# A change to a kernel

A Trainium2 kernel in raw Bass. Each change is traced through the code before it is run; then its result is given, and at the end why.

## The inputs

From the reference program:

~~~python
D_MODEL = 1024
BATCH = 1
SEQ = 256
DEPTH = 1
N_META = 16
BLOCK = 128
LEAD_PAD = BLOCK - N_META
SB_HEAD_DIM = 64
SB_WIDTH = D_MODEL // 2
SB_HEADS = SB_WIDTH // SB_HEAD_DIM
HG_HEAD_DIM = 128
HG_WIDTH = D_MODEL - SB_WIDTH
HG_HEADS = HG_WIDTH // HG_HEAD_DIM
MIX_WIDTH = SB_WIDTH + HG_WIDTH
IN_SPLITS = [SB_WIDTH, SB_WIDTH, SB_WIDTH, HG_WIDTH, HG_WIDTH, HG_WIDTH, HG_WIDTH]
IN_PROJ_WIDTH = sum(IN_SPLITS)
N_GROUPS = 4
EXPERTS_PER_GROUP = 8
N_EXPERTS = N_GROUPS * EXPERTS_PER_GROUP
TOP_K_IN_GROUP = 2
EXPERT_FF = D_MODEL // 2
MOE_BLOCK = 128
EPS = 1e-6
DEPTH_2 = 2
N_MEM = 256
HEAD_DIM = 64
MAIN_W = 3 * D_MODEL // 4
N_HEADS = MAIN_W // HEAD_DIM
MEM_HEADS = 4
MEM_W = D_MODEL - MAIN_W
MEM_HEAD_DIM = MEM_W // MEM_HEADS
MIX_W = MAIN_W + MEM_W
NSA_KV_HEADS = 1
NSA_KV_W = NSA_KV_HEADS * HEAD_DIM
CMP_LEN = 32
CMP_STRIDE = 16
CMP_HIDDEN = 4 * HEAD_DIM
SLC_BLOCK = 64
SLC_TOPK = 16
WINDOW = 512
NSA_Q_CHUNK = 64
FORCE_SCORE = 1.0e4
MOBA_BLOCK = 256
def setup_inputs(seed=0):
    out = dict(first_inputs(seed))
    for name, value in second_inputs(seed + 1).items():
        if name != "x":
            out[name + "_2"] = value
    return out
def setup_inputs(seed=0):
    import zlib
    import numpy as np
    out = dict(_drawn_inputs(seed))
    spreads = {}
    factors = {'hg_gain': 3.282,
     'g_ffn': 2.777,
     'b_router_group': 7.214,
     'b_router_expert': 6.059,
     'g_final': 2.701,
     'a_cmp_pe_k_2': 8.0,
     'a_cmp_w1_k_2': 3.085,
     'a_cmp_w2_k_2': 3.262,
     'a_cmp_pe_v_2': 6.098,
     'a_w_mem_kv_2': 2.828,
     'b_w_mem_kv_2': 2.88,
     'ffn_conv_b_2': 8.0}
    for name, (base, spread) in spreads.items():
        noise = np.random.default_rng([zlib.crc32(name.encode()), seed]).standard_normal(out[name].shape)
        drawn = base * np.exp(spread * noise) if base else spread * noise
        out[name] = jnp.asarray(drawn.astype(out[name].dtype))
    for name, factor in factors.items():
        out[name] = (out[name] * factor).astype(out[name].dtype)
    return out
~~~

## The kernel

This version passes the check below. Parts that the changes do not touch are left out, as marked.

~~~python
from contextlib import ExitStack
import concourse.bass as bass
import numpy as np
from concourse import mybir
F32 = mybir.dt.float32
BF16 = mybir.dt.bfloat16
U8 = mybir.dt.uint8
I32 = mybir.dt.int32
ALU = mybir.AluOpType
ACT = mybir.ActivationFunctionType
AX = mybir.AxisListType
P = 128
T = 256
TB = T // P
D = 1024
KT = D // P
META = 16
S1 = META + T
UNIT = 4096
RING = 6
HALF = 512
# ... lines 22 to 24 left out
EXPERTS = GROUPS * PER_GROUP
# ... lines 26 to 28 left out
MEM = 256
MEM_PAIRS = 2
SCALE = HD ** -0.5
CMP_LEN, CMP_STRIDE, CMP_HID = 32, 16, 256
N_CMP = (T - CMP_LEN) // CMP_STRIDE + 1
CMP_PAD = 16
BUCKETS, MAX_DIST = 32, 128
D_FF = 2816
# ... lines 37 to 44 left out
DUOS = EXPERTS // 2
# ... lines 46 to 48 left out
LAST_QUAD = DUOS // 2 - 2
SPARES = 4
# ... lines 51 to 54 left out
ARENA = 17340
DMA_SCRATCH = 8192
SCRATCH = 5
LOGITS = 8
# ... lines 59 to 69 left out
def bucket_table():
    def rows(dist):
# ... lines 72 to 81 left out
def ring_units():
    order = [("w_in", c) for c in (4, 3, 0, 1, 2)] + [("scratch", 0), ("w_in", 5), ("w_in", 6), ("w_out", 0), ("w_out", 1)]
# ... lines 84 to 91 stand in the diff
    start = len(order)
# ... lines 93 to 97 left out
    for i, key in enumerate(late):
# ... lines 99 to 103 left out
class Jobs:
    def __init__(self, banks):
        self.jobs, self.at, self.banks = [], {}, banks
    def add(self, name, engine, n):
        self.at[name] = len(self.jobs)
        self.jobs += [engine] * n
    def add_part(self, name, i, engine):
        self.at[name, i] = len(self.jobs)
        self.jobs.append(engine)
    def number(self, name, i=0):
        return self.at[name, i] if (name, i) in self.at else self.at[name] + i
    def bank(self, name, i=0):
        return self.number(name, i) % self.banks
# ... lines 117 to 124 left out
def beside(i):
    return {0: [("hgi", 0)], 2: [("hgi", 1)], 4: [("hgi", 2)], 5: [("hgis", 0)], 6: [("s0", 0), ("s1", 0), ("hgg", 0)], 7: [("ohg", 0)],
            9: [("hgg", 1)], 10: [("ohg", 1)]}.get(i, [])
# ... lines 128 to 141 stand in the diff
    return [("b_qm", 0), ("b_k", 0), ("step", 0), ("b_q", 0), ("step", 1), ("b_v", 0), ("step", 2), ("b_v", 1), ("step", 3), ("step", 4),
# ... lines 143 to 145 left out
def plan_jobs():
# ... lines 147 to 151 left out
    for what, i in first_block_order():
# ... lines 153 to 161 left out
        for what, part in beside(i):
            j.add_part(what, part, emptier(what, part))
    for what, part in last_rows():
        j.add_part(what, part, emptier(what, part))
    def add_normed(name):
        for tb in range(TB):
            j.add_part(name, 2 * tb, "A")
            if tb == 0:
# ... lines 170 to 179 stand in the diff
            for part in range(2):
                j.add_part(what, part, "V" if what == "cmp_l" else "A")
        elif what not in ("step", "summed", "last"):
# ... lines 183 to 186 left out
    for what, i in second_attention():
# ... lines 188 to 192 left out
def attention_units():
    units = []
    for layer in range(2):
# ... lines 196 to 202 left out
        memory = [(layer, "mem", pair, tb, 2 * pair) for pair in range(MEM_PAIRS) for tb in range(TB)]
        units += memory + main
    return units
def build(nc, x, meta_tokens, lb_logits, g_mix, w_in, sb_gain, hg_gain, w_out, g_ffn, w_router_group,
# ... lines 207 to 211 left out
    units, first_unit = ring_units()
    jobs = plan_jobs()
    att = attention_units()
    with ExitStack() as ctx:
        def sb(name, shape, dt=F32):
            return ctx.enter_context(nc.sbuf_tensor(name, shape, dt))
        def sem(name):
            return ctx.enter_context(nc.semaphore(name))
        bank = [ctx.enter_context(nc.psum_tensor(f"bank{i}", [P, HALF], F32)) for i in range(8)]
        ring = sb("ring", [P, RING, UNIT])
        X = sb("X", [P, TB, D])
        R = sb("R", [P, TB, D])
        wide_rows = sb("wide_rows", [P, KT * S1 + 2 * D])
        XT = wide_rows[:, 0:KT * S1].rearrange("p (k t) -> p k t", t=S1)
        rowvec = wide_rows[:, KT * S1:].rearrange("p (a d) -> p a d", d=D)
        arena_and_mem = sb("arena", [P, ARENA + UNIT // 2])
        arena = arena_and_mem[:, 0:ARENA]
        mem_kv = arena_and_mem[:, ARENA:].rearrange("p (a b c) -> p a b c", b=2, c=MEM)
        km, vm = [mem_kv[:, i] for i in range(2)], [mem_kv[:, 2 + i] for i in range(2)]
        ident = sb("ident", [P, P])
# ... lines 232 to 237 left out
        tri = sb("tri", [P, P])
# ... lines 239 to 242 left out
        w_router = sb("w_router", [P, KT, 36])
# ... lines 244 to 284 left out
        scratch = ring[:, SCRATCH, :]
        sbq = scratch[:, 0:4 * T].rearrange("p (a b) -> p a b", b=T)
        sbmask = scratch[:, 4 * T:4 * T + 2 * S1].rearrange("p (a b) -> p a b", b=S1)
# ... lines 288 to 296 stand in the diff
        dist_sb = arena[0:BUCKETS + 1, at_hgi:at_hgi + DIST_REV + DIST_FWD]
# ... lines 298 to 340 left out
        h_sums = [mem_kv[:, i].rearrange("p a b -> p (a b)").rearrange("p (s t) -> p s t", t=P) for i in (0, 2)] + [
            ab[2].rearrange("p (s t) -> p s t", t=P)]
# ... lines 343 to 353 stand in the diff
        squared, squares_read = sem("squared"), sem("squares_read")
# ... lines 355 to 361 left out
        job_done = sem("job_done")
# ... lines 363 to 374 left out
        moe = {k: sem(f"moe_{k}") for k in ("picks", "gathered", "taken", "gate_up", "silu", "hidden", "turned",
                                            "turned_copied", "down", "row", "extra_known", "gated", "combined")}
# ... lines 377 to 387 left out
        ln_done, normed = sem("ln_done"), sem("normed")
# ... lines 389 to 398 left out
        half_unit = UNIT // 2
# ... lines 400 to 404 left out
        x_half = X[:, :, :].rearrange("p b d -> p (b d)")
        w_at = {}
# ... lines 407 to 413 stand in the diff
            return 32 if units[n][0][:-1] == "ffn_in" else 16
        def use_count(n):
            return sum(arrivals(m) for m in range(n % RING, n + 1, RING))
        emptied = {"A": emptied_a, "V": emptied_v}
        def to_fill(pe, name, i=0):
            n = jobs.number(name, i)
            if n >= jobs.banks:
                engine, count = jobs.emptied(n - jobs.banks)
                pe.wait_ge(emptied[engine], count)
            return bank[n % jobs.banks]
        def filled(engine, name, i=0):
# ... lines 425 to 427 left out
        def wait_emptied(engine, name, i=0):
            who, count = jobs.emptied(jobs.number(name, i))
            engine.wait_ge(emptied[who], count)
        def wait_weights(pe, key):
            n = w_at[key]
            pe.wait_ge(landed[n % RING], use_count(n))
            return ring[:, n % RING, :]
# ... lines 435 to 447 left out
        for u, key in enumerate(att):
# ... lines 449 to 486 left out
        def weights_landed(engine, layer, what, j):
            n = ffn_at(layer, what, j)
            engine.wait_ge(landed[n % RING], use_count(n))
        head_parts = ((SB_HEADS, SB_D, 30), (HG_HEADS, P, 38))
        block = ctx.enter_context(nc.Block())
        @block.sync
# ... lines 493 to 500 stand in the diff
                "cmp_k": lambda c: kmaj(a_cmp_w1_k_2[0]),
                "cmp_v": lambda c: kmaj(a_cmp_w1_v_2[0]),
                "a_out": lambda c: kmaj(a_w_out_2[0, :, c * HALF:(c + 1) * HALF]),
                "kv": lambda c: kmaj(shared_w_kv_2[:, c * HALF:(c + 1) * HALF]),
                "b_in": lambda c: kmaj(b_w_in_2[0, :, c * HALF:(c + 1) * HALF]),
                "b_out": lambda c: kmaj(b_w_out_2[0, :, c * HALF:(c + 1) * HALF]),
# ... lines 507 to 518 stand in the diff
            for c, job in ((0, ("b_q", 1)), (1, ("b_q", 2))):
                last_job["b_in", c] = job
            for c in range(2):
                for w in ("a_out", "b_out"):
                    last_job[w, c] = (w, 2 + c)
            def wait_read(n):
# ... lines 525 to 532 stand in the diff
                    sp.wait_ge(job_done, jobs.number(*last_job[what, c]) + 1)
                elif what == "moe":
                    sp.wait_ge(moe["down" if c >= 4 else "gate_up"], 2 * (DUOS - 1 if c < SPARES else DUOS))
# ... lines 536 to 543 left out
            def load(n):
                what, c = units[n]
                if arrivals(n) == 0:
# ... lines 547 to 555 stand in the diff
                    for h in range(2):
                        sp.dma_start(dst[:, :, h, :], w[:, :, h, c * 256:(c + 1) * 256]).then_inc(landed[n % RING], 16)
                    return
                elif what[:-1] == "ffn_out":
                    rows = slice(c * 4 * P, min((c + 1) * 4 * P, D_FF))
                    src = kmaj(ffn_w_out_2[int(what[-1]), rows, :])
                    dst = slot(n, src.shape[1], src.shape[2])
                elif what == "moe":
                    name, half = FIRST_DUO[c]
                    dst = ring[:, n % RING, :].rearrange("p (r m) -> p r m", r=2)
                    src = experts[name][0].rearrange("e (p k) n -> p e (k n)", p=P)[:, 0:2, half * half_unit:(half + 1) * half_unit]
                else:
                    src = simple[what](c)
                    dst = slot(n, src.shape[1], src.shape[2])
                sp.dma_start(dst, src).then_inc(landed[n % RING], 16)
# ... lines 571 to 576 left out
            def next_unit(u, pair, spared):
                dst, arrived = place_of(u, spared)
                src = expert(u, pair)
                sp.dma_start(dst if isinstance(pair, int) else dst.rearrange("p (e m) -> p e m", e=1), src).then_inc(arrived, 16)
            def used_up(u, pairs):
                sp.wait_ge(moe["down" if u >= 4 else "gate_up"], pairs * 2)
# ... lines 583 to 605 left out
            base = first_unit["moe"]
# ... lines 607 to 618 left out
            sp.wait_ge(job_done, jobs.number("router", 1) + 1)
# ... lines 620 to 622 left out
            sp.dma_start(x_half, expert(4, 1, slice(0, half_unit))).then_inc(x_in, 16)
# ... lines 624 to 627 left out
            for u, (name, half) in enumerate(FIRST_DUO[:SPARES]):
                sp.wait_ge(moe["down" if name == "down" else "gate_up"], half + 1)
                next_unit(u, 2, False)
# ... lines 631 to 645 stand in the diff
            even_pair(LAST_QUAD, range(SPARES))
            sp.wait_ge(moe["extra_known"], 1)
            more = sp.value_load(extra[0:1, 0:1], min_val=0, max_val=PASSES - 1)
            with sp.If(more > 0):
                for u in range(6):
                    n = base + u
                    sp.wait_ge(landed[n % RING], use_count(n) - (0 if u < SPARES else 32))
                with sp.Fori(0, more) as p:
                    with sp.Fori(0, DUOS) as i:
                        sp.wait_ge(ov["done"], p * DUOS + i + 1)
# ... lines 656 to 658 left out
                sp.wait_ge(ov["done"], more * DUOS + 1)
                for u in range(6):
                    sp.dma_start(ring[:, (base + u) % RING, :], expert(u, DUOS - 2 if u < SPARES else DUOS - 3)).then_inc(ov_back, 16)
            even_pair(LAST_QUAD, range(SPARES, 6))
            for units_of, pairs, upper_in in (((0, 1, 2, 3), DUOS - 2, last_upper_in), ((4, 5), DUOS - 1, last_down_in)):
                for half in range(2):
                    for u in units_of:
                        used_up(u, pairs)
# ... lines 667 to 673 stand in the diff
            for i, (tb, cut) in enumerate(((0, slice(0, D)), (1, slice(0, HALF)), (1, slice(HALF, D)))):
                sp.wait_ge(ln_done, 8 + i)
                sp.dma_start(out[0, tb * P:(tb + 1) * P, cut], X[:, tb, cut]).then_inc(stored, 16)
            sp.wait_ge(stored, 16 * 3)
        @block.tensor
        def _(pe):
            def transposes(name, i, pairs):
                out_bank = to_fill(pe, name, i)
                for (rows, at, n), src in pairs:
                    last = pe.transpose(out_bank[0:rows, at:at + n], src, ident[0:n, 0:n])
                last.then_inc(job_done, 1)
            def product(dst, pairs):
                for k, (lhsT, rhs) in enumerate(pairs):
                    last = pe.matmul(dst, lhsT, rhs, start=k == 0, stop=k == len(pairs) - 1)
                return last
            def keep_awake(n, at):
                for _ in range(n):
                    pe.matmul(bank[at][:, :], zeros[:, 0:P], zeros[:, :], start=True, stop=True)
# ... lines 692 to 695 left out
            def turn_block(name, tb, ahead):
# ... lines 697 to 714 stand in the diff
                for r in range(2):
# ... lines 716 to 735 left out
            def distances(i):
                at, n = ((0, DIST_REV), (DIST_REV, DIST_FWD))[i]
                pe.wait_ge(dist_ready, 1)
# ... lines 739 to 760 stand in the diff
                w = w_in_unit(c)
                b = to_fill(pe, name, i)
                for r in range(1 if wide else 2):
                    m, n, src = (i, S1, slice(0, S1)) if wide else (2 * i + r, T, slice(META, S1))
                    last = product(b[:, r * T:r * T + n], [(w[:, k, m * P:(m + 1) * P], XT[:, k, src]) for k in range(KT)])
                last.then_inc(job_done, 1)
            def rows_job(name, i, c):
                w = w_in_unit(c)
                b = to_fill(pe, name, i)
                if i < 2:
                    at = META + i * P
                    product(b[:, :], [(XT[:, k, at:at + P], w[:, k, :]) for k in range(KT)]).then_inc(job_done, 1)
# ... lines 773 to 1070 left out
            def moe_down(e, i, first=False):
                for half in range(2):
# ... lines 1073 to 1078 left out
                    else:
                        arrived(e, "down", half, i)
                        w = of_pair(e or "first", "down", half)
                    outputs(e, half, w).then_inc(moe["down"], 1)
# ... lines 1083 to 1095 stand in the diff
                moe_gate_up(2, 1, i)
                moe_turn(2, i)
                moe_down(2, i)
# ... lines 1099 to 1104 left out
            moe_turn(0, 0)
# ... lines 1106 to 1112 stand in the diff
            more = pe.value_load(extra[0:1, 0:1], min_val=0, max_val=PASSES - 1)
            with pe.If(more > 0):
                with pe.Fori(0, more) as p:
                    with pe.Fori(0, DUOS // 2) as i:
                        pe.wait_ge(ov["picks"], p + 1)
                        pe.wait_ge(ov["done"], p * DUOS + i * 2 + 1)
                        gather(i, ov["gathered"]).then_inc(ov["gathered"], 1)
                        pe.wait_ge(ov["taken"], p * (DUOS // 2) + i + 1)
                        for r in range(2):
                            pe.wait_ge(ov["loaded"], p * (96 * DUOS) + i * 192 + 96 * (r + 1))
# ... lines 1123 to 1125 left out
                            pe.wait_ge(ov["gated"], p * (DUOS // 2) + i + 1)
# ... lines 1127 to 1136 left out
                pe.wait_ge(ov["taken"], more * (DUOS // 2) + 1)
                pe.wait_ge(ov["gated"], more * (DUOS // 2) + 1)
# ... lines 1139 to 1148 left out
            keep_awake(2, 0)
            moe_down(e, 0)
# ... lines 1151 to 1159 stand in the diff
                    _, kind, pair, tb, h = att[u]
# ... lines 1161 to 1171 left out
                def scores(together):
# ... lines 1173 to 1178 stand in the diff
                    before = together[0] - 1
# ... lines 1180 to 1204 left out
                def value_parts(u, seg):
# ... lines 1206 to 1209 left out
                    pairs = []
# ... lines 1211 to 1228 left out
                def values(together):
                    kind = att[together[0]][1]
                    if kind == "moba":
                        wait_emptied(pe, "b_v", 1 if att[together[0]][2] < 2 else 3)
# ... lines 1233 to 1240 stand in the diff
                        if first:
                            pe.wait_ge(at_oc, g)
                    if kind == "nsa":
                        sides = []
                        for u in together:
                            dst, pairs = value_parts(u, 0)
# ... lines 1247 to 1253 left out
                def step(i):
# ... lines 1255 to 1260 left out
                        trans(older[-1])
# ... lines 1262 to 1268 stand in the diff
                if c not in wa:
                    wa[c] = wait_weights(pe, ("a_in", c))[:, 0:KT * (A_CUTS[c + 1] - A_CUTS[c])].rearrange("p (k n) -> p k n", k=KT)
                return lambda k: wa[c][:, k, at - A_CUTS[c]:at - A_CUTS[c] + n]
# ... lines 1272 to 1276 left out
            def tiles(name, job, w_of_tiles):
                b = to_fill(pe, name, job)
# ... lines 1279 to 1289 stand in the diff
                    twice(b, T, a_cols(1024 if i else 832, 64)).then_inc(job_done, 1)
# ... lines 1291 to 1295 left out
            def compressed(what):
                if what == "cmp_h":
                    pe.wait_ge(cmp_in, 1)
                    wc = [wait_weights(pe, (key, 0)).rearrange("p (j n) -> p j n", n=CMP_HID) for key in ("cmp_k", "cmp_v")]
# ... lines 1300 to 1305 left out
                elif what == "cmp_hT":
                    wait_emptied(pe, "cmp_h")
                    for kv in range(2):
                        b = to_fill(pe, "cmp_hT", kv)
                        rows = slice(32 * kv, 32 * kv + N_CMP)
# ... lines 1311 to 1351 left out
            for what, i in first_attention():
# ... lines 1353 to 1357 left out
                elif what == "last":
                    for job in range(4):
# ... lines 1360 to 1368 stand in the diff
                def up_sums(u, i, at, weights, columns):
# ... lines 1370 to 1377 left out
                def summed(rows, i):
                    return lambda k: rows[:, i, k * P:(k + 1) * P]
                def first_columns(u, j):
                    weights_landed(pe, layer, "in", u // 2)
                    up_sums(u, j, 0, as_loaded(u, 0, j), turned(j, 0))
                def up(u):
# ... lines 1384 to 1406 left out
                    up_sums(u, 1, 1, summed(s, 3), turned(1, 1)).then_inc(ph["tile"], 1)
                def down(p, which):
# ... lines 1409 to 1414 left out
                def pair_summed(p):
                    if p < 2:
                        pe.wait_ge(ph["h_sums"], p + 1)
# ... lines 1418 to 1445 stand in the diff
                    if p % 2 == 0:
                        weights_landed(pe, layer, "out", p // 2)
                    pe.wait_ge(ph["hidden"], 2 * p + 2)
                    if p == 0:
                        pe.wait_ge(ph["summed"], FFT - 3)
# ... lines 1451 to 1453 left out
                        pe.wait_ge(ph["summed"], FFT - 1)
# ... lines 1455 to 1551 left out
        def _(act):
            step = chained(act, act_step)
            def empty(name, i, *moves):
                b = filled(act, name, i)
                for dst, src, func in moves:
                    last = act.activation(dst, src(b), func)
                last.then_inc(emptied_a, 1)
# ... lines 1559 to 1701 left out
            mixed_squares(1, 1)
# ... lines 1703 to 1711 stand in the diff
            def empty_normed(name, gain, bias, k_norm=None):
                if k_norm is not None:
                    norm_root(k_norm, 0)
                for tb in range(TB):
                    for j in range(2 - tb):
                        b = filled(act, name, 2 * tb + j)
                        for r in range(4):
                            k = 4 * j + r
                            dst, src = XT[:, k, tb * P:(tb + 1) * P], b[:, r * P:(r + 1) * P]
                            if bias is None:
                                last = act.activation(dst, src, ACT.Copy, scale=gain[:, k:k + 1])
                            else:
                                last = act.activation(dst, src, ACT.Identity, scale=cols[:, gain + k:gain + k + 1],
                                                      bias=cols[:, bias + k:bias + k + 1])
# ... lines 1726 to 1733 stand in the diff
            act.activation(sm(240, 2), sm(240, 2), ACT.Exp).then_inc(router_exp, 1)
# ... lines 1735 to 1743 left out
            def moe_turned(e, i, first=False):
                act.wait_ge(moe["turned"], i * 2 + (e + 1))
# ... lines 1746 to 1760 stand in the diff
# ... lines 1761 to 1769 left out
            moe_quad(LAST_QUAD)
# ... lines 1771 to 1778 stand in the diff
                for n, signal in ((0, y_squared), (1, sq_ready)):
                    act.activation(R[:, tb, n * HALF:(n + 1) * HALF], bank[4 + 2 * tb + n][:, :], ACT.Square,
                                   accum_out=sm(604 + 2 * tb + n, 1)).then_inc(signal, 1)
# ... lines 1782 to 1789 stand in the diff
            empty_normed("xTa", cols[:, PACK["g_final"][0]:PACK["g_final"][0] + KT], None)
# ... lines 1791 to 1812 left out
            def first_other(what, i):
# ... lines 1814 to 1847 left out
                elif what == "a_qm":
                    empty("a_qm", 0, (qmT[:, :, :], pair, ACT.Copy))
# ... lines 1850 to 1857 stand in the diff
# ... lines 1858 to 1860 left out
            def ffn(layer):
# ... lines 1862 to 1864 left out
                def keep_first(u):
                    act.wait_ge(ph["tile"], u + 1)
                    if u >= 2:
                        act.wait_ge(ph["summed"], u - 1)
                    act.activation(ab[u % 2][:, 0:P], up_banks[layer][u % 4][0][:, 0:P], ACT.Copy).then_inc(ph["kept"], 1)
                def tap(u):
                    act.wait_ge(ph["summed"], u + 1)
# ... lines 1872 to 2227 left out
            def moe_quad(i, first=False, rows_taken=False):
                if not rows_taken:
                    moe_row(0, i, first)
                moe_hidden(1, i, first)
                moe_taken(1, i)
                moe_gated(1, i)
                moe_row(1, i, first)
                moe_hidden(2, i)
# ... lines 2236 to 2425 left out
                def add(tb, n):
                    b = filled(dve, name, 2 * tb + n)
                    if (name, tb, n) == ("b_out", 1, 1):
                        dve.wait_ge(last_out, 1)
                    v = X[:, tb, n * HALF:(n + 1) * HALF]
                    count_emptied(stt(v, v, ALPHA, b[:, :], ALU.mult, ALU.add))
                    emptied_self()
                return add
            def add_y(name):
                first = phase_sems[name]["first"]
# ... lines 2436 to 2440 left out
                def add(tb, n):
                    if (tb, n) == (0, 0):
                        dve.wait_ge(phase_sems[name]["kept"], FFT + 1)
                        stt(rows(0, 0), rows(0, 0), ALPHA, product(1), ALU.mult, ALU.add)
                        dve.wait_ge(first, 2)
                        step(tt(u2, u2, product(6), ALU.add))
                        stt(rows(0, 1), rows(0, 1), ALPHA, u2, ALU.mult, ALU.add)
                        step(stt(both, both, ALPHA, halves(u2), ALU.mult, ALU.add))
                        dve.wait_ge(first, 3)
                        tt(rows(0, 1), rows(0, 1), product(5), ALU.add)
                        tt(rows(1, 1), rows(1, 1), product(5), ALU.add)
                        dve.wait_ge(first, 4)
                        step(tt(rows(0, 0), rows(0, 0), product(2), ALU.add))
                    elif (tb, n) == (0, 1):
                        dve.wait_ge(first, 5)
                        step(tt(rows(0, 1), rows(0, 1), product(3), ALU.add))
                    elif (tb, n) == (1, 1):
                        dve.wait_ge(first, 6)
                        step(tt(both, both, halves(product(7)), ALU.add))
                    else:
                        dve.wait_ge(first, 7)
                        step(tt(rows(1, 0), rows(1, 0), product(4), ALU.add))
# ... lines 2463 to 2543 left out
        def _(pool):
# ... lines 2545 to 2591 left out
            def gated_norm(tb):
                wait_emptied(pool, "ohg", tb)
                rows = R[:, tb, HALF:2 * HALF]
# ... lines 2595 to 2599 left out
                pool.tensor_tensor(rows, rows, hgg[:, tb, :], ALU.mult).then_inc(gated_normed, 1)
# ... lines 2601 to 2605 left out
            pool.wait_ge(job_done, jobs.number("mT1", 1) + 1)
# ... lines 2607 to 2610 left out
            def load_rowvec(*vectors):
# ... lines 2612 to 2617 stand in the diff
            for t in (pc, vz, hidT):
# ... lines 2619 to 2701 left out
~~~

## The check

Each version is built for the chip and then run in the instruction-level simulator with its race detector on. The run must end, and the outputs must be finite and agree with the reference within bounds. A version can fail by a data race, a semaphore race, a deadlock, NaN or inf, wrong values, a read of memory that it has not written, or a refusal by the build. The simulator fills memory that was never written with NaN and refuses most reads of bytes that still belong to an earlier tile.

## Change 1, to the kernel above

~~~diff
--- before.py
+++ after.py
@@ -84,8 +84,8 @@
     first = {"moe": len(order)}
     order += [("moe", u) for u in range(len(DUO_UNITS))]
     first["second"] = len(order)
-    order += [("mem", 0), ("mem_kv_a", 0), ("a_in", 0), ("a_in", 1), ("a_in", 2), ("cmp_k", 0)]
-    order += [("mem", 1), ("a_out", 0), ("cmp_v", 0), ("mem_kv_b", 0), ("a_out", 1)]
+    order += [("a_in", 0), ("a_in", 1), ("a_in", 2), ("cmp_k", 0), ("cmp_v", 0), ("free", 5)]
+    order += [("a_out", 0), ("free", 1), ("free", 2), ("a_out", 1), ("free", 4)]
     def ffn(layer):
         first[f"ffn{layer}"] = len(order)
         order.extend([(f"ffn_in{layer}", j) for j in range(STEPS_F)] + [(f"ffn_out{layer}", j) for j in range((STEPS_F + 1) // 2)])
@@ -128,14 +128,12 @@
 def last_rows():
     return [("mT0", 0), ("mT0", 1), ("w_out0", 0), ("mT1", 0), ("mT1", 1), ("w_out0", 1), ("x2T0", 0), ("w_out1", 0), ("x2T0", 1),
             ("w_out1", 1), ("x2T1", 0), ("x2T1", 1), ("router", 0), ("router", 1), ("cbT", 0)]
-def between(name, tb):
-    return {("xTa", 0): [("mem_a", 0)], ("xTa", 1): [("mem_a", 1)], ("xTf0", 0): [("mem_b", 2)], ("xTf0", 1): [("mem_b", 3)]}.get((name, tb), [])
 def emptier(what, i):
     return "V" if what in ("s1", "w_out0", "w_out1", "router") or (what, i) == ("x2T1", 1) else "A"
 def first_attention():
-    return [("a_q", 0), ("a_kv", 0), ("a_q", 1), ("a_q", 2), ("a_kv", 1), ("cmp_h", 0), ("a_qm", 0), ("cmp_hT", 0), ("step", 0),
-            ("a_v", 0), ("cmp_kv", 0), ("step", 1), ("mem_a", 2), ("cmp_l", 0), ("mem_a", 3), ("step", 2), ("mem_b", 0), ("step", 3),
-            ("step", 4), ("mem_b", 1), ("step", 5), ("cmp_pT", 0), ("step", 6), ("summed", 6), ("step", 7), ("step", 8), ("summed", 7),
+    return [("a_qm", 0), ("a_kv", 0), ("step", 0), ("a_q", 0), ("step", 1), ("cmp_h", 0), ("a_kv", 1), ("cmp_hT", 0), ("step", 2),
+            ("a_q", 1), ("cmp_kv", 0), ("step", 3), ("a_q", 2), ("cmp_l", 0), ("step", 4), ("a_v", 0), ("step", 5), ("cmp_pT", 0),
+            ("step", 6), ("summed", 6), ("step", 7), ("step", 8), ("summed", 7),
             ("step", 9), ("step", 10), ("summed", 0), ("step", 11), ("step", 12), ("summed", 1), ("step", 13), ("step", 14), ("step", 15),
             ("summed", 2), ("step", 16), ("step", 17), ("summed", 3), ("step", 18), ("step", 19), ("last", 0)]
 def second_attention():
@@ -170,10 +168,7 @@
                 j.add_part(name, 1, "A")
             else:
                 j.add(name + "_last", "V", 1)
-            for what, part in between(name, tb):
-                j.add_part(what, part, "A")
     j.add("pos", "V", 1)
-    j.add("memT", "A", 4)
     add_normed("xTa")
     for what, i in first_attention():
         if what in ("cmp_hT", "cmp_l", "cmp_pT"):
@@ -288,9 +283,7 @@
         at_zm = 4 * T + 2 * S1
         zm = [scratch[:, at_zm + i * S1:at_zm + (i + 1) * S1] for i in range(3)]
         wTs = [scratch[:, at_zm + 3 * S1 + i * 3 * P:at_zm + 3 * S1 + (i + 1) * 3 * P] for i in range(2)]
-        mem_slot = [n for n, key in enumerate(units) if key == ("mem", 0)][0] % RING
-        mem_rows = ring[:, mem_slot, 0:TB * D].rearrange("p (b d) -> p b d", d=D)
-        memT = ring[:, mem_slot, TB * D:TB * D + KT * MEM].rearrange("p (k t) -> p k t", t=MEM)
+        memT = [X[:, k % 2, k // 2 * MEM:(k // 2 + 1) * MEM] for k in range(KT)]
         vflat = rowvec[:, :, :].rearrange("p a b -> p (a b)")
         sbv = vflat[:, 0:3 * HALF].rearrange("p (a b) -> p a b", b=HALF)
         kT_rows = vflat[:, 3 * HALF:4 * HALF]
@@ -343,11 +336,16 @@
         by_dist = nc.dram_tensor("by_dist", [HEADS, DIST_REV + DIST_FWD], F32).ap()
         by_token = nc.dram_tensor("by_token", [HEADS, P, T], F32).ap()
         by_block = nc.dram_tensor("by_block", [HEADS, CMP_PAD, T], F32).ap()
+        by_memory = nc.dram_tensor("by_memory", [P, UNIT // 2], F32).ap()
+        mem_stage = [(0, MEM, w_router[:, :, :].rearrange("p k n -> p (k n)")[:, 0:MEM]), (MEM, P, tri[:, :]),
+                     (MEM + P, P, wide_rows[:, 0:P])]
         expanded = sem("expanded")
         spare_in = [sem(f"spare_in{i}") for i in range(SPARES)]
         last_upper_in, last_down_in = sem("last_upper_in"), sem("last_down_in")
         landed = [sem(f"landed{i}") for i in range(RING)]
-        in_x, in_mem, in_small, in_dist = sem("in_x"), sem("in_mem"), sem("in_small"), sem("in_dist")
+        in_x, in_small, in_dist = sem("in_x"), sem("in_small"), sem("in_dist")
+        mem_in, mem_weights_in, mem_turned, mem_kept = sem("mem_in"), sem("mem_weights_in"), sem("mem_turned"), sem("mem_kept")
+        mem_made, mem_staged, mem_stored, mem_back = sem("mem_made"), sem("mem_staged"), sem("mem_stored"), sem("mem_back")
         in_pack, in_pack1 = sem("in_pack"), sem("in_pack1")
         head_ms, head_root = sem("head_ms"), sem("head_root")
         gated_normed, stick_rows = sem("gated_normed"), sem("stick_rows")
@@ -407,7 +405,7 @@
         for n, key in enumerate(units):
             w_at[key] = n
         def arrivals(n):
-            if units[n] == ("mem", 1) or units[n][0] in ("scratch", "none"):
+            if units[n][0] in ("scratch", "none", "free"):
                 return 0
             if units[n][0] == "moe":
                 return 16 * (DUOS // 2 if units[n][1] < SPARES else DUOS)
@@ -493,8 +491,6 @@
         def _(sp):
             kmaj = lambda w: w.rearrange("(k p) n -> p k n", p=P)
             simple = {
-                "mem_kv_a": lambda c: kmaj(a_w_mem_kv_2[0]),
-                "mem_kv_b": lambda c: kmaj(b_w_mem_kv_2[0]),
                 "w_in": lambda c: kmaj(w_in[0, :, c * HALF:(c + 1) * HALF]),
                 "w_out": lambda c: kmaj(w_out[0, :, c * HALF:(c + 1) * HALF]),
                 "a_in": lambda c: kmaj(a_w_in_2[0, :, A_CUTS[c]:A_CUTS[c + 1]]),
@@ -507,12 +503,12 @@
             }
             def slot(n, a, b):
                 return ring[:, n % RING, 0:a * b].rearrange("p (a b) -> p a b", b=b)
-            last_job = {("mem_kv_a", 0): ("mem_a", 3), ("mem_kv_b", 0): ("mem_b", 3), ("mem", 1): ("mem_b", 3),
+            last_job = {("free", 1): ("a_q", 2), ("free", 2): ("a_v", 0), ("free", 4): ("cmp_h", 0),
                         ("w_out", 0): ("w_out1", 0), ("w_out", 1): ("w_out1", 1), ("cmp_k", 0): ("cmp_h", 0), ("cmp_v", 0): ("cmp_h", 0)}
             for c, job in ((4, ("hgf", 3)), (3, ("hgq", 1)), (5, ("hgi", 2)), (6, ("hgg", 1)), (0, ("sbq", 1)),
                            (1, ("sbk", 3)), (2, ("sbv", 2))):
                 last_job["w_in", c] = job
-            for c, job in ((0, ("a_q", 1)), (1, ("a_kv", 1)), (2, ("a_v", 0))):
+            for c, job in ((0, ("a_q", 1)), (1, ("a_q", 2)), (2, ("a_v", 0))):
                 last_job["a_in", c] = job
             for c, job in ((0, ("b_k", 1)), (1, ("b_k", 2)), (2, ("b_v", 3))):
                 last_job["kv", c] = job
@@ -525,8 +521,8 @@
                 what, c = units[n]
                 if what == "scratch":
                     sp.wait_ge(wT_used, 2 * SB_HEADS)
-                elif (what, c) == ("mem", 0):
-                    return
+                elif (what, c) == ("free", 5):
+                    sp.wait_ge(moe["down"], 2 * DUOS)
                 elif (what, c) == ("b_out", 1):
                     sp.wait_ge(last_out, 1)
                 elif (what, c) in last_job:
@@ -547,9 +543,6 @@
                     return
                 if n >= RING:
                     wait_read(n - RING)
-                if what == "mem":
-                    sp.dma_start(mem_rows, mem_2[0].rearrange("(b p) d -> p b d", p=P)).then_inc(landed[n % RING], 16)
-                    return
                 if what[:-1] == "ffn_in":
                     w = ffn_w_in_2[int(what[-1])].rearrange("(k p) (h n) -> p k h n", p=P, h=2)
                     dst = ring[:, n % RING, :].rearrange("p (k h n) -> p k h n", h=2, n=256)
@@ -631,15 +624,27 @@
             for u in range(SPARES, 6):
                 used_up(u, 2)
                 next_unit(u, 2, False)
-            def odd_pair(i):
+            sp.dma_start(X[:, :, :], mem_2[0].rearrange("(b p) d -> p b d", p=P)).then_inc(mem_in, 16)
+            def mem_weights(layer, i):
+                used_up(0, i * 2 + 1)
+                src = kmaj((a_w_mem_kv_2, b_w_mem_kv_2)[layer][0])
+                sp.dma_start(slot(base, src.shape[1], src.shape[2]), src).then_inc(mem_weights_in, 16)
+            def odd_pair(i, memory=None):
                 for u in range(6):
+                    if u == SPARES and memory is not None:
+                        mem_weights(memory, i)
                     used_up(u, i * 2 + (0 if u < SPARES else 1))
                     next_unit(u, i * 2 + 1, u < SPARES)
             def even_pair(i, of=range(6)):
                 for u in of:
                     used_up(u, i * 2 + (1 if u < SPARES else 2))
                     next_unit(u, i * 2 + 2, False)
-            with sp.Fori(1, LAST_QUAD) as i:
+            for layer in range(2):
+                odd_pair(1 + layer, memory=layer)
+                even_pair(1 + layer, (1, 2, 3))
+                sp.wait_ge(mem_made, 2 * layer + 2)
+                even_pair(1 + layer, (0, 4, 5))
+            with sp.Fori(3, LAST_QUAD) as i:
                 odd_pair(i)
                 even_pair(i)
             odd_pair(LAST_QUAD)
@@ -667,7 +672,12 @@
                         dst, arrived = place_of(u, u < SPARES)
                         sp.dma_start(dst[:, part_of(half)], expert(u, DUOS - 1, part_of(half))).then_inc(upper_in if half else arrived, 16)
             second = first_unit["second"]
-            for u in (0, 1, 2, 3, 4, 5, 8, 9, 10, 7):
+            for u in (2, 1, 0):
+                load(second + u)
+            used_up(1, DUOS)
+            sp.wait_ge(mem_stored, 16 * 3 * 4)
+            sp.dma_start(arena_and_mem[:, ARENA:ARENA + half_unit], by_memory).then_inc(mem_back, 16)
+            for u in (3, 4, 6, 9):
                 load(second + u)
             for key in first_unit["late"]:
                 load(w_at[key])
@@ -697,18 +707,6 @@
                 pe.wait_ge(normed, ahead + tb + 1)
                 for j in range(2):
                     transposes(*((name + "_last", 0) if (tb, j) == (1, 1) else (name, 2 * tb + j)), [((P, r * P, P), X[:, tb, (4 * j + r) * P:(4 * j + r + 1) * P]) for r in range(4)])
-            def normed_to_cols(name, ahead, rows=X, ready=normed, awake=(0, 0, 0), at=(5, 5, 5)):
-                for tb in range(TB):
-                    keep_awake(awake[tb], at[tb])
-                    pe.wait_ge(ready, ahead + tb + 1)
-                    for j in range(2):
-                        transposes(*((name + "_last", 0) if (tb, j) == (1, 1) else (name, 2 * tb + j)), [((P, r * P, P), rows[:, tb, (4 * j + r) * P:(4 * j + r + 1) * P]) for r in range(4)])
-                    for what, part in between(name, tb):
-                        mem_product(what, part)
-                keep_awake(awake[2], at[2])
-                for j in range(3):
-                    wait_emptied(pe, name, j)
-                wait_emptied(pe, name + "_last")
             pe.wait_ge(pool_const, 3)
             pe.wait_ge(in_x, 32)
             for j in range(KT // 2):
@@ -739,22 +737,28 @@
                 pe.wait_ge(in_dist, 32)
                 b = to_fill(pe, "dist", i)
                 pe.matmul(b[0:HEADS, 0:n], dist_rel, dist_sb[:, at:at + n], start=True, stop=True).then_inc(job_done, 1)
-            def mem_columns(j):
-                if j == 0:
-                    pe.wait_ge(landed[mem_slot], use_count(w_at["mem", 0]))
-                transposes("memT", j, [((P, r * T + tb * P, P), mem_rows[:, tb, (2 * j + r) * P:(2 * j + r + 1) * P])
-                                       for r in range(2) for tb in range(TB)])
-            def mem_product(name, part):
-                if (name, part) == ("mem_a", 0):
-                    wait_emptied(pe, "memT", 3)
-                w = wait_weights(pe, ("mem_kv" + name[-2:], 0)).rearrange("p (k n) -> p k n", n=HALF)
-                b = to_fill(pe, name, part)
-                m = part % 2
-                if part < 2:
-                    pairs = [(w[:, k, m * P:(m + 1) * P], memT[:, k, :]) for k in range(KT)]
-                else:
-                    pairs = [(memT[:, k, m * P:(m + 1) * P], w[:, k, MEM:2 * MEM]) for k in range(KT)]
-                product(b[:, 0:MEM], pairs).then_inc(job_done, 1)
+            def mem_columns():
+                pe.wait_ge(mem_in, 16)
+                for j in range(4):
+                    if j >= 2:
+                        pe.wait_ge(mem_kept, j - 1)
+                    for r in range(2):
+                        for tb in range(TB):
+                            last = pe.transpose(bank[2 + j % 2][:, r * T + tb * P:r * T + (tb + 1) * P],
+                                                X[:, tb, (2 * j + r) * P:(2 * j + r + 1) * P], ident[:, :])
+                    last.then_inc(mem_turned, 1)
+            def mem_product(layer, side):
+                w = ring[:, base % RING, :].rearrange("p (k n) -> p k n", n=HALF)
+                if side == 0:
+                    pe.wait_ge(mem_weights_in, 16 * (layer + 1))
+                pe.wait_ge(moe["taken"], 2 * (layer + 2) + side + 1)
+                for m in range(2):
+                    if side == 0:
+                        pairs = [(w[:, k, m * P:(m + 1) * P], memT[k]) for k in range(KT)]
+                    else:
+                        pairs = [(memT[k][:, m * P:(m + 1) * P], w[:, k, MEM:2 * MEM]) for k in range(KT)]
+                    last = product(bank[2 + side][:, m * MEM:(m + 1) * MEM], pairs)
+                last.then_inc(mem_made, 1)
             def w_in_unit(c):
                 return wait_weights(pe, ("w_in", c)).rearrange("p (k n) -> p k n", n=HALF)
             def cols_job(name, i, c, wide):
@@ -1083,13 +1087,22 @@
             def moe_combine(e, i):
                 pe.wait_ge(moe["row"], i * 2 + (e + 1))
                 combine(e).then_inc(moe["combined"], 1)
-            def moe_quad(i, first=False, combined=False):
+            def moe_quad(i, first=False, combined=False, memory=None):
+                if memory == 0:
+                    mem_columns()
                 moe_gate_up(1, 0, i, first)
                 if not combined:
                     moe_combine(0, i)
                 moe_gate_up(1, 1, i)
+                if memory == 0:
+                    pe.wait_ge(mem_kept, 4)
+                elif memory == 1:
+                    pe.wait_ge(mem_staged, 2)
                 moe_gather(1, i)
                 moe_turn(1, i)
+                if memory is not None:
+                    for side in range(2):
+                        mem_product(memory, side)
                 moe_down(1, i, first)
                 moe_gate_up(2, 0, i)
                 moe_combine(1, i)
@@ -1106,7 +1119,10 @@
             moe_down(0, 0)
             pe.wait_ge(moe["picks"], 2)
             moe_quad(0, first=True)
-            with pe.Fori(1, LAST_QUAD) as i:
+            for layer in range(2):
+                moe_quad(1 + layer, memory=layer)
+            pe.wait_ge(mem_staged, 4)
+            with pe.Fori(3, LAST_QUAD) as i:
                 moe_quad(i)
             moe_combine(0, LAST_QUAD)
             pe.wait_ge(moe["extra_known"], 1)
@@ -1151,9 +1167,6 @@
             keep_awake(3, 0)
             pe.wait_ge(moe["row"], e + 1)
             combine(e, final=True)
-            for j in range(4):
-                mem_columns(j)
-            attention = [0]
             def attend(layer):
                 sets = sets_of(layer)
                 def score_parts(u):
@@ -1173,6 +1186,7 @@
                     _, kind, pair, _, _ = att[together[0]]
                     if kind == "mem":
                         wait_emptied(pe, "b_qm" if layer else "a_qm")
+                        pe.wait_ge(mem_back, 16)
                     else:
                         wait_emptied(pe, "b_q" if layer else "a_q", pair // 2)
                         wait_emptied(pe, *(("b_k", pair // 2) if layer else ("a_kv", 1)))
@@ -1233,8 +1247,6 @@
                     elif kind == "nsa":
                         for name, i in (("a_v", 0), ("cmp_kv", 0), ("cmp_pT", 0), ("cmp_pT", 1)):
                             wait_emptied(pe, name, i)
-                    elif layer == 0:
-                        wait_emptied(pe, "mem_a", 3)
                     pe.wait_ge(at_tc, together[-1] + 1)
                     for u in together:
                         g, first = group_of(u)
@@ -1262,7 +1274,9 @@
                     if i >= LATE + 1:
                         values(sets[i - LATE - 1])
                 return step
-            normed_to_cols("xTa", 0)
+            keep_awake(6, jobs.bank("xTa", 2))
+            for tb in range(TB):
+                turn_block("xTa", tb, 0)
             wa = {}
             def a_cols(at, n):
                 c = max(c for c in range(3) if A_CUTS[c] <= at)
@@ -1279,11 +1293,22 @@
                 for i, w_of in enumerate(w_of_tiles):
                     last = product(b[:, i * T:(i + 1) * T], [(w_of(k), XT[:, k, 0:T]) for k in range(KT)])
                 last.then_inc(job_done, 1)
+            def first_project_a(tb):
+                b = to_fill(pe, "a_qm") if tb == 0 else bank[jobs.bank("a_qm")]
+                for r in range(2):
+                    w = a_cols(1188 + r * P, P)
+                    for k in range(KT):
+                        if (tb, r) == (0, 0) and k % 4 == 0:
+                            wait_emptied(pe, "xTa", k // 4)
+                        last = pe.matmul(b[:, r * T + tb * P:r * T + (tb + 1) * P], w(k), XT[:, k, tb * P:(tb + 1) * P], start=k == 0, stop=k == KT - 1)
+                return last
+            first_project_a(0)
+            wait_emptied(pe, "xTa", 2)
+            wait_emptied(pe, "xTa_last")
+            first_project_a(1).then_inc(job_done, 1)
             def first_projections(what, i):
                 if what == "a_q":
                     tiles("a_q", i, [a_cols((2 * i + r) * P, P) for r in range(2)])
-                elif what == "a_qm":
-                    tiles("a_qm", 0, [a_cols(1188 + r * P, P) for r in range(2)])
                 elif what == "a_kv":
                     b = to_fill(pe, "a_kv", i)
                     twice(b, 0, a_cols(896 if i else 768, 64))
@@ -1360,9 +1385,7 @@
                         a_out_part(job, (4, 5)).then_inc(job_done, 1)
                 elif what[:3] == "cmp":
                     compressed(what)
-                elif what[:3] == "mem":
-                    mem_product(what, i)
-                else:
+                elif what != "a_qm":
                     first_projections(what, i)
             def ffn(layer, name, ahead):
                 ph = phase_sems[f"ffn{layer}"]
@@ -1418,28 +1441,23 @@
                         pe.wait_ge(ph["w_sums"], 4 * (FFT + p + 1))
                     else:
                         pe.wait_ge(ph["pair_sums"], SUM_ORDER.index(p) + 1)
-                early = 2 + layer
+                early, behind = (((0, 1), (0, 1)), ((2, 0), (3, 1), (2, 1), (3, 0))) if layer == 0 else (((0, 1, 2), (0, 1, 2)), ((3, 0), (3, 1)))
                 if layer == 0:
                     turn_block(name, 0, ahead)
-                for what, part in between(name, 0):
-                    mem_product(what, part)
                 for j in range(2):
                     wait_emptied(pe, name, j)
-                    for u in range(early):
+                    for u in early[j]:
                         first_columns(u, j)
                     if j == layer - 1:
                         turn_block(name, 1, ahead)
                 if layer == 0:
                     turn_block(name, 1, ahead)
-                for what, part in between(name, 1):
-                    mem_product(what, part)
+                    for u, j in behind[:2]:
+                        first_columns(u, j)
                 wait_emptied(pe, name, 2)
                 wait_emptied(pe, name + "_last")
-                for what, part in between(name, 1):
-                    wait_emptied(pe, what, part)
-                for u in range(early, 4):
-                    for j in range(2):
-                        first_columns(u, j)
+                for u, j in behind[2 - 2 * layer:]:
+                    first_columns(u, j)
                 for u in range(FFT):
                     up(u)
                 for p in range(LAST_PAIRS[0]):
@@ -1703,9 +1721,6 @@
             mixed_root(1)
             rows_scaled(1)
             other("cbT", 0)
-            def mem_kept(what, part):
-                dst = (km, vm)[part // 2][0 if what == "mem_a" else 1]
-                empty(what, part, (dst[:, part % 2, :], lambda b: b[:, 0:MEM], ACT.Copy))
             def norm_root(k, tb):
                 act.wait_ge(stat_ready, 5 + 2 * k + tb)
                 act.activation(sm(600 + tb, 1), sm(600 + tb, 1), ACT.Sqrt).then_inc(sq_ready, 1)
@@ -1726,8 +1741,6 @@
                         last.then_inc(emptied_a, 1)
                     if k_norm is not None and tb == 0:
                         norm_root(k_norm, 1)
-                    for what, part in between(name, tb):
-                        mem_kept(what, part)
             act.wait_ge(router_arg, 1)
             act.activation(sm(200, 8), sm(200, 8), ACT.Exp).then_inc(router_exp, 1)
             act.wait_ge(router_arg, 2)
@@ -1746,15 +1759,34 @@
                 if not first:
                     act.wait_ge(moe["combined"], i * 2 + (e - 1))
                 turned(e).then_inc(moe["turned_copied"], 1)
-            def moe_quad(i, first=False):
+            def mem_columns():
+                for j in range(4):
+                    act.wait_ge(mem_turned, j + 1)
+                    act.activation(X[:, :, j * MEM:(j + 1) * MEM], bank[2 + j % 2][:, :].rearrange("p (a t) -> p a t", t=T),
+                                   ACT.Copy).then_inc(mem_kept, 1)
+            def mem_out(n):
+                act.wait_ge(mem_made, n + 1)
+                if n:
+                    act.wait_ge(mem_stored, 16 * 3 * n)
+                for at, w, v in mem_stage:
+                    last = act.activation(v, bank[2 + n % 2][:, at:at + w], ACT.Copy)
+                last.then_inc(mem_staged, 1)
+            def moe_quad(i, first=False, memory=None):
+                if memory == 0:
+                    mem_columns()
                 moe_silu(1, i, first)
                 moe_turned(1, i, first)
+                if memory is not None:
+                    for side in range(2):
+                        mem_out(2 * memory + side)
                 moe_silu(2, i)
                 moe_turned(2, i)
             moe_silu(0, 0, first=True)
             moe_turned(0, 0, first=True)
             moe_quad(0, first=True)
-            with act.Fori(1, LAST_QUAD) as i:
+            for layer in range(2):
+                moe_quad(1 + layer, memory=layer)
+            with act.Fori(3, LAST_QUAD) as i:
                 moe_quad(i)
             act.wait_ge(moe["extra_known"], 1)
             more = act.value_load(extra[0:1, 0:1], min_val=0, max_val=PASSES - 1)
@@ -1771,8 +1803,6 @@
             e = DUOS - 1
             moe_silu(e, 0)
             moe_turned(e, 0)
-            def mem_turned(j):
-                empty("memT", j, (memT[:, 2 * j:2 * j + 2, :], lambda b: b[:, :].rearrange("p (a t) -> p a t", t=T), ACT.Copy))
             act.activation(sm(7, 1), sm(7, 1), ACT.Sqrt)
             for tb in range(TB):
                 act.wait_ge(sums_ready, tb + 1)
@@ -1782,8 +1812,6 @@
                 act.wait_ge(sq_ready, 4 + 2 * tb)
                 act.wait_ge(stat_ready, 3 + tb)
                 act.activation(sm(12 + tb, 1), sm(605 + 2 * tb, 1), ACT.Sqrt, scale=1.0 / D, bias=sm(10 + tb, 1)).then_inc(sq_ready, 1)
-            for j in range(4):
-                mem_turned(j)
             def empty_ln(name, layer, which):
                 at = PACK_ROWS + layer * LAYER_ROWS
                 empty_normed(name, at + LAYER_PACK[f"ln{which}_g"][0], at + LAYER_PACK[f"ln{which}_b"][0], 2 * layer + which - 1)
@@ -1850,8 +1878,6 @@
                 elif what == "cmp_pT":
                     for j, n in enumerate((2, 1)):
                         empty("cmp_pT", j, (pcT[:, 2 * j:2 * j + n, :], lambda b, n=n: b[:, 0:n * T].rearrange("p (a t) -> p a t", t=T), ACT.Copy))
-                else:
-                    mem_kept(what, i)
             step_0 = attend(0)
             for what, i in first_attention():
                 if what == "step":
@@ -2612,6 +2638,12 @@
                 for i, v in enumerate(vectors):
                     src = bass.AP(tensor=v.tensor, offset=v.offset, ap=[[0, P], [1, D]])
                     pool.dma_start(rowvec[:, i, :], src).then_inc(rowvec_in, 16)
+            for n in range(4):
+                layer, side = divmod(n, 2)
+                pool.wait_ge(mem_staged, n + 1)
+                for at, w, v in mem_stage:
+                    to = (2 * side + layer) * HALF + at
+                    pool.dma_start(by_memory[:, to:to + w], v).then_inc(mem_stored, 16)
             pool.wait_ge(moe["down"], 2 * DUOS)
             load_rowvec(g_final)
             pool.wait_ge(sums_ready, 2)
~~~

### Trace

1. Hunks in order.
- `ring_units`: second phase becomes a_in 0-2, cmp_k, cmp_v, free5, a_out0, free1, free2, a_out1, free4.
- Plans: `between`, memT and mem_a/mem_b jobs go; a_qm comes first.
- `memT` moves to X. New: DRAM `by_memory`, `mem_stage` (w_router, tri, wide_rows), eight semaphores.
- `arrivals`, `last_job`, `wait_read` learn "free".
- SP loads memory rows into X, memory weights into ring slot `base`, and km/vm back from DRAM.
- PE: transposes and products on banks 2 and 3 inside quads 1 and 2; new waits; a_qm split by token block; reordered ffn first columns.
- ACT: copies X in place, stages products. Pool stores them.

2. Ring slots. Six moe units at `base` make second = base+6. The old and new lists both hold 11 units, so ffn0 still starts at second+11, relative slot 5.
- Slot 5: +11 calls `wait_read` on free5, which waits `moe["down"]` for `2 * DUOS`.
- Slot 0: a_out0 (+6) waits a_in0's last job a_q 1.
- Slot 1: +13 waits free1, a_q 2. That job follows a_kv 1 in the new list, so the changed `last_job` is right.
- Slot 2: free2 waits a_v. Slot 3: a_out1 waits cmp_h. Slot 4: free4 waits cmp_h.
All successors wait for the real last readers named by the tables. "free" arrives 0, so `use_count` stays exact.

3. SP against PE, layer 0 (i=1). `odd_pair(1, memory=0)`: units 0-3 wait gate_up >= 4 and go to spares with pair 3. At u=4, `used_up(0, 3)` waits gate_up >= 6, so pair 2 has left ring unit 0; then the weights load. Units 4 and 5 wait down >= 6. `even_pair(1, (1,2,3))` loads pair 4. `mem_made` >= 2 then releases unit 0. Can PE need unit 0 with pair 4 before that? PE runs gate_up(1) on duo 3 from spares, then mem_product, then down(1), then gate_up(2) on duo 4. The memory product precedes the need, so no cycle. Layer 1 (i=2): gate_up >= 10, weights wait 32, mem_made 4. SP then resumes at 3 up to LAST_QUAD=6, matching PE and ACT.

4. Landed counts. Memory weights increment `mem_weights_in`, not `landed`, so the moe counts are undisturbed. An integer pair takes the plain branch of `next_unit`, already used with pair 2.

5. X. Does the row load hit live data? `x_half` held unit 4 of pair 1. The new DMA follows `used_up(u, 2)` for 4 and 5, down >= 4, so duos 0 and 1 are finished. Transpose j reads X[:, tb, 256j..256j+255] for both tb; ACT writes `X[:, :, j*MEM:(j+1)*MEM]` after mem_turned j+1. This is the very region read. Result k=2j+r sits at X[:, r, 256j:], equal to `memT[k]` with k%2=r, k//2=j. Later transposes touch other columns.

6. Banks 2 and 3. j=0 uses 2, j=1 uses 3, j=2 waits kept 1, j=3 waits kept 2. The gather of quad 1 waits `mem_kept` 4. Products wait taken 5 and 6 in quad 1, 7 and 8 in quad 2. That fits two takings per gather with one initial gather. Gather in quad 2 waits staged 2, and staged 4 precedes quad 3. The bank lists of gate_up, turn and down are left out.

7. Product layout. Each bank gets m=0 at columns 0-255, then m=1 at 256-511, each a closed start/stop group; clearing the written bits for m=1 leaves m=0's data intact. Stage widths 256+128+128 cover 512. `to = (2 * side + layer) * HALF + at` gives km 0, km 1, vm 0, vm 1, which is mem_kv's order.

8. Stage reuse. mem_out(n) waits `mem_stored` at 48n; each store triple is issued only after staged n+1. The threshold needs all DMAs issued so far, so no partial sum can satisfy it. SP's 192 covers all twelve before reading `by_memory`. w_router has 8*36=288 floats, enough for 256. Its reader, the router, finished before MoE. Whether tri is read afterwards, and what else MoE keeps in wide_rows, is left out.

9. The last stage read from wide_rows against ACT's later write of XT in xTa. Is it ordered? ACT has no wait for 192, and SP's wait does not precede the a_in loads. However, Pool issues `load_rowvec(g_final)` after those stores. The Trainium skill's DMA page says a software-generated DMA posts its +1 on all 16 engines, each increment landing only after earlier writes of that engine. A consumer of the full `rowvec_in` count therefore has the stores behind it, if the hidden DVE norm waits on it before `normed`. This is the thinnest edge, and no printed line breaks it.

10. mem_back. SP writes the mem_kv range after gate_up 2*DUOS and mem_stored 192. PE waits mem_back at memory scores of both layers, which also covers values and so replaces the removed mem_a and mem_b waits. SP's next loads, 3 and 4, do not depend on PE's step 0. Loads 6 and 9 wait a_q 1 and cmp_h, while cmp_k and cmp_v are issued earlier, so no cycle.

11. a_qm. tb 0 waits xTa 0 at k=0 and xTa 1 at k=4; tb 1 follows xTa 2 and xTa_last. The four groups use disjoint columns sequentially and close individually. One job_done follows the last. The loop skips a_qm, and it is first in the job plan, so the numbering agrees.

12. Steps. Even if memory takes only two sets, step 2 has a_q 0 and a_kv 1 before it. a_q 1 precedes step 3. cmp_pT keeps its place before step 6 and was already a wait of the nsa values. cmp_h precedes a_kv 1, and a_kv 0 carries the 768/832 columns.

13. ffn order. Layer 0 issues (2,0),(3,1) then (2,1),(3,0). Does (3,1) need (3,0) first? `keep_first` reads bank [0] columns 0:P alone, and `up` closes with `up_sums(u, 1, 1, ...)`, which suggests separate products per i. Both XT halves for block 0 are already awaited. Every (u,j) occurs once: 4+4 for layer 0, 6+2 for layer 1. The body of up_sums is left out.

14. keep_awake writes the bank of xTa job 2 without `to_fill`. Its number depends on hidden plan lines; nothing printed places a live reader there.

15. Weighing: ring reuse, semaphore counts, layouts and PE/SP/ACT ordering all close. The riskiest new access is the staging in wide_rows, with later XT writes ordered only through Pool's following `load_rowvec(g_final)`. Should that edge be absent, the failure would be a data race. The forecast is a pass.

Verdict before the run: it passes the check (chance of passing: 69 in 100).

### Result

The version failed with a data race.

~~~text
RaceCondition: Single-core race (core 0)
WRITE(wide_rows) without proper synchronization with prior op READ(wide_rows) that updates mem_stored to 192, but this WRITE only waited on mem_stored >= 144. The prior op is SDMA packets on SWDGE queue 0 (qPoolDynamic) engines 0,1,2,3,4,5,6,7,8,9,10,11,12,13,14,15 (#16 on engine 0).
Prior Instruction I-9460 :  PL DMACopy out=[dt.float32@by_memory_set+1920:[[2048, 128], [1, 128]]] in=[dt.float32@wide_rows_set:[[4224, 128], [1, 128]]] queue=qPoolDynamic mode=Copy oob_is_err=True cce_op=AluOpType.bypass single_packet=False ant_dge_precooked=False  update:S[mem_stored]+=16
Current Instruction I-6313 : ACT Activation wait:S[job_done]>=99 out=[dt.float32@wide_rows_set:[[4224, 128], [1, 128]]] in=[dt.float32@bank2_set:[[512, 128], [1, 128]], 0, dt.float32@cols_set+108:[[312, 128], [1, 1]], 0] func=ActivationFunctionType.Copy 
~~~

## Trying a fix

Steps 9 and 15 located this fault: the last `wide_rows` store raises `mem_stored` to 192, while ACT's 144 comes from `mem_out(3)`. The Pool edge offered there did not order I-6313. ACT's own wait for 192 before `empty_normed("xTa", ...)` supplies the missing order directly.

~~~diff
--- before.py
+++ after.py
@@ -1816,4 +1816,5 @@
                 at = PACK_ROWS + layer * LAYER_ROWS
                 empty_normed(name, at + LAYER_PACK[f"ln{which}_g"][0], at + LAYER_PACK[f"ln{which}_b"][0], 2 * layer + which - 1)
+            act.wait_ge(mem_stored, 16 * 3 * 4)
             empty_normed("xTa", cols[:, PACK["g_final"][0]:PACK["g_final"][0] + KT], None)
             def attend(layer):
~~~

Four rounds of three stores give exactly 192, so the wait closes the read of `wide_rows` before its first overwrite. Pool issues the last round once ACT has raised `mem_staged` to 4, long before this wait, so no cycle arises. Only ACT's copy of block 0 at k 0 falls in the staged 128 columns. A hidden later use of `tri`, or another race that this one masked, remains the risk; a pass is likely. Chance of passing: 80 in 100.

The patched version deadlocked.

~~~text
DeadlockException: Deadlock detected!
simulate(): machine quiescent with 46 timeline(s) still parked — deadlock:
  core 0 I-10055: parked on DeviceAcquire { device: Engine { engine: Activation, component: WAIT_STAGE }, role: OTHER, parts: DeviceParts { mask: 65535, mode: 0 } }
  core 0 I-10056: parked on DeviceAcquire { device: Engine { engine: Activation, component: WAIT_STAGE }, role: OTHER, parts: DeviceParts { mask: 65535, mode: 0 } }
  core 0 I-2930: parked on DeviceAcquire { device: Engine { engine: PE, component: WAIT_STAGE }, role: OTHER, parts: DeviceParts { mask: 65535, mode: 0 } }
  core 0 I-2930: parked on SemWait { wait: SyncWait { sync_type: semaphore, id: 242, ant_name: Some("at_biased"), wait_mode: sem_ge_imm, wait_value: Some(10), wait_reg: None }, receive_overhead_ns: 29 }
[cut]
~~~

### A second try, on top of the first

The first race is gone: PE has left `xTa` and now waits in attention for `at_biased` 10; ACT's queue stands full. The message is cut before the vector engine's park, so its wait is inferred. Change 1's `first_attention` puts `a_v` after `cmp_l` and step 4; the old list had it before step 1. The compressed softmax likely takes its gates from `a_v`. The vector engine then likely stops at `cmp_l`, before biasing step 4's scores; ACT likely waits at `cmp_l` for the vector engine and cannot reach `a_v`; PE, past `a_v`, waits at step 5. Two counts per memory unit and one per nsa unit make 10 the sixth unit. A repair must have `a_v` emptied before `cmp_l` on every engine; moving one entry of the shared list does that.

~~~diff
--- before.py
+++ after.py
@@ -133,5 +133,5 @@
 def first_attention():
     return [("a_qm", 0), ("a_kv", 0), ("step", 0), ("a_q", 0), ("step", 1), ("cmp_h", 0), ("a_kv", 1), ("cmp_hT", 0), ("step", 2),
-            ("a_q", 1), ("cmp_kv", 0), ("step", 3), ("a_q", 2), ("cmp_l", 0), ("step", 4), ("a_v", 0), ("step", 5), ("cmp_pT", 0),
+            ("a_q", 1), ("cmp_kv", 0), ("step", 3), ("a_q", 2), ("a_v", 0), ("cmp_l", 0), ("step", 4), ("step", 5), ("cmp_pT", 0),
             ("step", 6), ("summed", 6), ("step", 7), ("step", 8), ("summed", 7),
             ("step", 9), ("step", 10), ("summed", 0), ("step", 11), ("step", 12), ("summed", 1), ("step", 13), ("step", 14), ("step", 15),
~~~

The plan and the engines' streams follow the same list, so job numbers and emptied counts move together. `a_v` needs `a_in` 2 and `xTa`, both ready by then, and ACT can empty it after step 3 without step 4's bias. `free` 1 and 2 still name the last readers of their slots. The inferred gate dependency rests on left-out lines, and a fault behind the deadlock may show; a pass is somewhat more likely than not. Chance of passing: 66 in 100.

The patched version passed the check.

The two runs confirm both halves in simulation (the patched version was not run on a chip): the wait ended the race, and adding the move ended the deadlock. It cures both; the move was not run without the wait. It gives up `a_v` between steps 4 and 5. The gate, the softmax's stall, ACT's wait at `cmp_l` and PE's step 5 were guesses at left-out lines. "A repair must" and "on every engine" say too much: one engine empties a job, and the passing run does not tell the place ahead of `cmp_l` from the place ahead of step 4.

## Why change 1 failed

A stage buffer may be overwritten once the stores that read it are complete. The rule comes from the message and from the Trainium skill's DMA page, where the completion semaphore is the ordering an author has. Before the change these stores did not exist: ACT put the memory products straight into `km` and `vm`.

The runs showed a second fault. In in-order streams that wait on each other, the item that produces a result must not stand behind one that waits, directly or through other engines, for the item that needs the result. The old list had `a_v` ahead of `cmp_l`; the change turned that round. The passing run bears out that the move ends the deadlock; what at `cmp_l` needs `a_v` is left out.

Harm from the race on a chip is unclear (not run): quads 3 to 6 and the last duo lie between the stores and the overwrite.

The trace in hindsight. Step 9 reached the right pair and then let it go. It noted "ACT has no wait for 192", but let Pool's later `load_rowvec(g_final)` vouch for the stores "if the hidden DVE norm waits on it". The increments of that load do follow earlier writes engine by engine; the unproved part was that anyone waits for them before the xTa copies. The detector found no such order.

The printed code was enough to raise this fault. `if n: act.wait_ge(mem_stored, 16 * 3 * n)` ends at 144 while twelve stores give 192, and neither the `mem_made` nor the `mem_staged` waits report that a store has finished reading. Step 15 turned the open edge into a pass, and its "PE/SP/ACT ordering all close" was false: ACT's write raced, and the order of the engines' streams deadlocked. Step 8 covers reuse among the four rounds and SP's read back, but not the next owner of `wide_rows`.

The deadlock lay behind the race. Step 12 checked that inputs come before the steps that use them, but not that `a_v` had moved behind `cmp_l`. The printed lists show that reversal, which was a reason for doubt; the wait that makes it fatal is left out. The slot, count and offset arithmetic in steps 2, 3, 7 and 8 recounts correctly.

To carry over. When a change borrows a live buffer as a staging area for DMA stores, check that its next writer is ordered after the last store, for example by its own wait for that count or through an engine that waited for it; the count that guards reuse within the staging loop is not enough. Do not let a later DMA on the same queue stand in for that wait unless a wait for its full count is shown before the write, and every engine that carried the stores posts one of its increments after them. When a change also reorders a list that several engines follow, compare every pair whose order it reversed: a first fault can hide a deadlock there.
